# A change to a kernel

A Trainium2 kernel in Tile for eight cores. Each change is traced through the code before it is run; then its result is given, and at the end why.

## The inputs

From the reference program:

~~~python
D_MODEL = 2048
BATCH = 1
SEQ = 256
DEPTH = 2
DEC_BATCH = 1
DEC_SEQ = 512
PAST_LEN = 128
HEAD_DIM = 64
N_HEADS_TOTAL = D_MODEL // HEAD_DIM
H_C = N_HEADS_TOTAL // 4
H_A = (N_HEADS_TOTAL - H_C) // 2
H_B = N_HEADS_TOTAL - H_C - H_A
KV_A = H_A // 4
KV_B = H_B // 4
KV_C = H_C // 4
C_PATTERNS = ((128, 1), (512, 4), (2048, 16))
N_C_GROUPS = len(C_PATTERNS)
D_MIX = (H_A + H_B + H_C) * HEAD_DIM
BLOCK = 128
WIN_A = 128
GRID_W = 64
ROPE_THETA = 10000.0
T5_BUCKETS = 32
T5_MAX_DISTANCE = 1024
N_BIAS_HEADS = H_A + N_C_GROUPS * H_C
RMS_EPS = 1e-6
NEG_INF = -1e30
SPLIT_SIZES = (
    H_A * HEAD_DIM, KV_A * HEAD_DIM, KV_A * HEAD_DIM, H_A * HEAD_DIM,
    H_B * HEAD_DIM, KV_B * HEAD_DIM, KV_B * HEAD_DIM, H_B * HEAD_DIM,
    N_C_GROUPS * H_C * HEAD_DIM, N_C_GROUPS * KV_C * HEAD_DIM, N_C_GROUPS * KV_C * HEAD_DIM, H_C * HEAD_DIM,
)
D_IN_PROJ = sum(SPLIT_SIZES)
kernel_name = "hybrid_parallel_group_encoder"
_drawn_inputs = setup_float32
def setup_float32(seed: int = 0) -> dict:
    key = jax.random.key(0)
    ks = jax.random.split(key, 13)
    f32 = jnp.float32
    return {
        "x_prompt": jax.random.normal(ks[0], (BATCH, SEQ, D_MODEL), f32),
        "x_sample": jax.random.normal(ks[1], (DEC_BATCH, DEC_SEQ, D_MODEL), f32),
        "ln_g": 1.0 + 0.05 * jax.random.normal(ks[2], (DEPTH, D_MODEL), f32),
        "w_in": jax.random.normal(ks[3], (DEPTH, D_MODEL, D_IN_PROJ), f32) * D_MODEL ** -0.5,
        "q_norm_a": 1.0 + 0.05 * jax.random.normal(ks[4], (DEPTH, HEAD_DIM), f32),
        "k_norm_a": 1.0 + 0.05 * jax.random.normal(ks[5], (DEPTH, HEAD_DIM), f32),
        "sink_a": 0.5 * jax.random.normal(ks[6], (DEPTH, H_A), f32),
        "q_norm_b": 1.0 + 0.05 * jax.random.normal(ks[7], (DEPTH, HEAD_DIM), f32),
        "k_norm_b": 1.0 + 0.05 * jax.random.normal(ks[8], (DEPTH, HEAD_DIM), f32),
        "q_norm_c": 1.0 + 0.05 * jax.random.normal(ks[9], (DEPTH, HEAD_DIM), f32),
        "k_norm_c": 1.0 + 0.05 * jax.random.normal(ks[10], (DEPTH, HEAD_DIM), f32),
        "rel_bias": 0.1 * jax.random.normal(ks[11], (T5_BUCKETS, N_BIAS_HEADS), f32),
        "w_out": jax.random.normal(ks[12], (DEPTH, D_MIX, D_MODEL), f32) * D_MIX ** -0.5,
    }
def setup_float32(seed=0):
    import zlib
    import numpy as np
    out = dict(_drawn_inputs(seed))
    spreads = {}
    factors = {'ln_g': 6.004,
     'q_norm_a': 8.0,
     'k_norm_a': 8.0,
     'sink_a': 8.0,
     'q_norm_b': 8.0,
     'k_norm_b': 8.0,
     'q_norm_c': 8.0,
     'k_norm_c': 8.0,
     'rel_bias': 8.0}
    for name, (base, spread) in spreads.items():
        noise = np.random.default_rng([zlib.crc32(name.encode()), seed]).standard_normal(out[name].shape)
        drawn = base * np.exp(spread * noise) if base else spread * noise
        out[name] = jnp.asarray(drawn.astype(out[name].dtype))
    for name, factor in factors.items():
        out[name] = (out[name] * factor).astype(out[name].dtype)
    return out
def setup_inputs():
    return {k: jnp.asarray(v).astype(jnp.bfloat16) for k, v in setup_float32(0).items()}
~~~

## The kernel

This version passes the check below. Parts that the changes do not touch are left out, as marked.

~~~python
import contextlib
import math
import numpy as np
import ml_dtypes
import concourse.bass as bass
from concourse import mybir
dt = mybir.dt
ALU = mybir.AluOpType
ACTF = mybir.ActivationFunctionType
AX = mybir.AxisListType
F32, F32R, F16, BF = dt.float32, dt.float32r, dt.float16, dt.bfloat16
ALL = [list(range(8))]
EPS = 1e-6
NEG = -1e30
TOK = 768
NCH = 16
S_U2 = 1.0 / 64.0
S_MIX = 1.0 / 16.0
WT = 33
NW = 2 * WT + 1
def input_shard_spec():
    return {}
def _bucket(rel):
    half, me = 16, 8
    n = np.abs(rel)
    lr = np.log(np.maximum(n, 1).astype(np.float32) / np.float32(me)).astype(np.float32)
    lr = lr / np.float32(math.log(1024 / me))
    large = np.minimum(me + (lr * np.float32(half - me)).astype(np.int32), half - 1)
    return np.where(rel > 0, half, 0) + np.where(n < me, n, large)
def _onehot(cols, rows):
    out = np.zeros((rows, len(cols)), np.float32)
    for i, (rel, row) in enumerate(cols):
        out[_bucket(np.array([rel]))[0], i] = 1.0
        if row is not None:
            out[row, i] = 1.0
    return out
# ... lines 37 to 68 left out
    fl = np.zeros((8, 128, 8), np.float32)
# ... lines 70 to 89 left out
def kernel(tc, ins, outs):
    nc = tc.nc
    pid = nc.partition_id()
    def within(e, lo, hi_):
        return nc.s_assert_within(e, lo, hi_, skip_runtime_bounds_check_because="pid is in range(8)")
# ... lines 95 to 102 left out
    SB = tc.tile_pool(name="sb", bufs=1)
    UP = tc.tile_pool(name="up", bufs=1)
    ST = tc.tile_pool(name="st", bufs=1)
    WK = tc.tile_pool(name="wk", bufs=2)
    PB = tc.tile_pool(name="pb", bufs=5, space=bass.MemoryType.PSUM)
    PX = tc.tile_pool(name="px", bufs=3, space=bass.MemoryType.PSUM)
    DR = tc.tile_pool(name="dr", bufs=1, space=bass.MemoryType.DRAM)
    with SB as sb, UP as up, WK as wk, PB as pb, PX as px, DR as dr, contextlib.ExitStack() as es_:
        st = es_.enter_context(ST)
        nc.scalar.preload_act_table_set("natural_log_exp_and_others")
        id32 = sb.tile([128, 128], F32, name="id32", tag="id32")
        nc.sync.dma_start(out=id32[:], in_=cst["ident"][:, :])
        id16 = sb.tile([128, 128], F16, name="id16", tag="id16")
        idb = sb.tile([128, 128], BF, name="idb", tag="idb")
# ... lines 117 to 119 left out
        XR = ins["x_prompt"].rearrange("o (i a b) c -> b (o i) a c", a=2, b=2), ins["x_sample"].rearrange("o (i r) c -> (o i) r c", r=4)
        glr = sb.tile([16, 128], BF, name="glr", tag="glr")
        nc.scalar.dma_start(out=glr[:], in_=ins["ln_g"][0].rearrange("(t p) -> t p", p=128))
        xn = []
        for c in range(2):
            if c == 1:
                oh = sb.tile([34, 7 * NW], BF, name="oh", tag="kA")
                nc.sync.dma_start(out=oh[:], in_=cst["oh"][:, :])
                ohg = sb.tile([34, 385], BF, name="ohg", tag="kB")
                nc.sync.dma_start(out=ohg[:], in_=cst["ohg"][:, :])
            t = st.tile([128, 6, 1024], BF, name="xn", tag="xn", bufs=2)
# ... lines 131 to 135 left out
        flags = sb.tile([128, 8], F32, name="flags", tag="flags")
        nc.gpsimd.dma_start(out=flags[:], in_=cst["flags"][bass.ds(pid, 1), :, :].rearrange("o p f -> (o p) f"))
        rbs = sb.tile([34, 6], BF, name="rbs", tag="rbs")
# ... lines 139 to 143 left out
        jf = sb.tile([128, 128], BF, name="jf", tag="jf")
        nc.sync.dma_start(out=jf[:], in_=cst["flip"][:, :])
        bo32 = wk.tile([128, 128], F32, name="bo32", tag="bo32", bufs=1)
        nc.sync.dma_start(out=bo32[:], in_=cst["bones"][:, :])
        j16 = sb.tile([128, 128], F16, name="j16", tag="j16")
        nc.gpsimd.tensor_copy(out=j16[:], in_=jf[:])
        nt = sb.tile([14, 128], BF, name="nt", tag="nt")
# ... lines 151 to 153 left out
        pg = px.tile([128, 16], BF, name="pg", tag="aux")
        nc.tensor.transpose(pg[:], glr[:], idb[0:16, 0:16])
        glf = sb.tile([128, NCH], F32, name="glf", tag="glf")
        nc.vector.tensor_copy(out=glf[:], in_=pg[:])
        u1 = up.tile([128, NCH, TOK], F32R, name="u1", tag="u1", offset=0)
        ms4 = sb.tile([128, 6, 4], F32, name="ms4", tag="ms4")
        def xt_chunk(c):
            for k in range(4):
                kt = c * 4 + k
                if kt % 2:
                    ps = px.tile([128, TOK], BF, name="pst", tag="aux")
                else:
                    ps = pb.tile([128, TOK], BF, name="pst", tag="sc")
# ... lines 167 to 172 left out
        def xs_chunk(c):
            for b in range(6):
                if b % 3 == 1:
                    junk = st.tile([128, 512], BF, name="junkd", tag="junkd", bufs=2)
                    nc.vector.tensor_tensor_reduce(out=junk[:], in0=xn[c][:, b, :], in1=xn[c][:, b, :], scale=1.0, scalar=0.0, op0=ALU.mult, op1=ALU.add, accum_out=ms4[:, b, c:c + 1])
                else:
                    junk = st.tile([128, 512], BF, name="junka", tag="junka", bufs=2)
                    nc.scalar.activation(out=junk[:], in_=xn[c][:, b, :], func=ACTF.Square, accum_out=ms4[:, b, c:c + 1])
        xt_chunk(0)
        xt_chunk(1)
        rbf = sb.tile([34, 6], BF, name="rbf", tag="rbf")
        nc.vector.tensor_scalar(out=rbf[:, 0:3], in0=rbs[:, 0:3], scalar1=flags[0:34, 7:8], scalar2=None, op0=ALU.mult)
        nc.vector.tensor_scalar(out=rbf[:, 3:6], in0=rbs[:, 3:6], scalar1=-1.0, scalar2=None, op0=ALU.mult)
        ln = sb.tile([4, 7, 256], BF, name="ln", tag="tabp")
        nc.gpsimd.tensor_scalar(out=ln[:], in0=id32[0:4, 0:1].unsqueeze(2).to_broadcast([4, 7, 256]), scalar1=0.0, scalar2=flags[0:4, 6:7], op0=ALU.mult, op1=ALU.add)
        gln = sb.tile([2, 6, 256], BF, name="gln", tag="rb")
        nc.gpsimd.memset(gln[:], -NEG)
        pl = px.tile([4, 7 * NW], F32, name="pl", tag="aux")
        nc.tensor.matmul(pl[:], rbf[:, 0:4], oh[:], start=True, stop=True)
        nc.vector.tensor_copy(out=ln[:, :, 127 - WT:128 + WT], in_=pl[:].rearrange("p (d t) -> p d t", t=NW))
        pl2 = px.tile([2, 385], F32, name="pl2", tag="aux")
# ... lines 194 to 202 left out
        LD = dr.tile([4 * 1792 + 1536 + 512], BF, name="lines", tag="lines")
        qgain, kgain = [], []
        kty = within(jj - cj, 0, 1)
        def rope_load(l):
            out = []
            for nm, N, gains in (("k", 384, kgain), ("q", TOK, qgain)):
                for cs, g in (("cos", 0), ("sin", 1)):
                    P = 64 if nm == "q" else 128
                    if l == 0:
                        t = sb.tile([128, N], F32, name=f"rt{nm}{cs}{l}", tag=f"rt{nm}{cs}")
                        b = t
                    else:
                        t = sb.tile([128, 2 * N], F16, name=f"rt{nm}{cs}{l}", tag=f"rt{nm}{cs}")
                        b = wk.tile([128, TOK], F32, name="rtb", tag="w768")
                    src = cst[cs][bass.ds(kty, 1), :, bass.ds(half * 384, 384)] if nm == "k" else cst[cs][bass.ds(hi, 1), 0:64, :]
                    nc.sync.dma_start(out=b[:P, :N], in_=src.rearrange("o p t -> (o p) t"))
                    out.append((t, b, P, N, gains, l, g))
            return out
        w_in, w_out = ins["w_in"], ins["w_out"]
        def load_w(l, hook=None):
            W = w_in[l].rearrange("(t p) c -> p t c", p=128)
# ... lines 224 to 240 left out
            def ld(i, eng):
                t = sb.tile([128, NCH, 128], BF, name=f"w{l}_{i}", tag="w", bufs=5)
                for d0, c0, n in pieces[i]:
                    eng.dma_start(out=t[:, :, d0:d0 + n], in_=W[:, :, bass.ds(c0, n)])
                wts[i] = t
            wo = sb.tile([128, 8, 2, 256], BF, name=f"wo{l}", tag="wo")
            ab = w_out[l][0:1536, bass.ds(pid * 256, 256)].rearrange("(r s) c -> s r c", s=192)
            cc_ = w_out[l][1536:2048, bass.ds(pid * 256, 256)].rearrange("(r s) c -> s r c", s=64)
            def ld_rest(i):
                if i < 3:
                    ld((4, 5, 7)[i], nc.sync)
                else:
                    nc.sync.dma_start(out=wo[:, :, 0, :], in_=ab[0:128])
                    nc.sync.dma_start(out=wo[0:64, :, 1, :], in_=ab[128:192])
                    nc.sync.dma_start(out=wo[64:128, :, 1, :], in_=cc_)
            for i in (0, 1, 2):
                ld(i, nc.sync)
            if hook is not None:
                hook()
            ld(3, nc.sync)
            ld(6, nc.sync)
            if l:
                for i in range(4):
                    ld_rest(i)
            return wts, wo, ld_rest
        TABS = []
        SKB = []
        RT = []
        def load_tables():
            RT.append(rope_load(0))
            with nc.allow_non_contiguous_dma(reason="small"):
                for l in range(2):
                    sk = sb.tile([128, 3], BF, name=f"skb{l}", tag=f"skb{l}")
                    nc.sync.dma_start(out=sk[:], in_=ins["sink_a"][l:l + 1, bass.ds(rem * 3, 3)].to_broadcast([128, 3]))
                    SKB.append(sk)
            nc.sync.dma_start(out=LD[0:4 * 1792].rearrange("(p l) -> p l", p=4), in_=ln[:].rearrange("p d t -> p (d t)"))
            for k in range(2):
                nc.sync.dma_start(out=LD[7168 + 768 * k:7168 + 768 * k + 768].rearrange("(p l) -> p l", p=1), in_=gln[k:k + 1, 3 * k:3 * k + 3, :].rearrange("p d t -> p (d t)"))
            def win(o, P, D, J):
                v = LD[o:o + D * 256].rearrange("(o d j) -> o d j", o=1, j=256)[:, :, 0:J]
                a = list(list(x) for x in v.ap)
                return bass.AP(v.tensor, v.offset, [[1, P]] + a[1:])
            tab = sb.tile([128, 28, 128], BF, name="tab", tag="tab")
            nc.sync.dma_start(out=tab[:], in_=win(0, 128, 28, 128))
            tp = sb.tile([128, 28, 64], BF, name="tabp", tag="tabp")
            tg = sb.tile([128, 4, 128], BF, name="tg", tag="tg")
            nc.sync.dma_start(out=tg[:], in_=win(7168 + 256, 128, 4, 128))
            tgp = sb.tile([128, 5, 64], BF, name="tgp", tag="tgp")
            for rl in range(2):
                ps_ = slice((1 - rl) * 64, (1 - rl) * 64 + 64)
                nc.sync.dma_start(out=tgp[ps_, :, :], in_=win(7168 + (1 - rl) * 256 + 64, 64, 5, 64))
            TABS.extend([tab, tp, tg, tgp])
        weights = load_w(0, load_tables)
        bones = sb.tile([128, 128], F32R, name="bones", tag="bones")
        nc.vector.tensor_copy(out=bones[:], in_=bo32[:])
        ones32 = sb.tile([128, 128], F32, name="ones32", tag="ones32")
        nc.vector.memset(ones32[:], 1.0)
        onesr = sb.tile([128, 128], F32R, name="onesr", tag="onesr")
        nc.vector.tensor_copy(out=onesr[:], in_=ones32[:])
        ones_s = sb.tile([128, 128], F32R, name="ones_s", tag="ones_s")
        nc.vector.tensor_scalar(out=ones_s[:], in0=ones32[:], scalar1=1.0 / (16 * 2048), scalar2=None, op0=ALU.mult)
        pn = px.tile([128, 14], BF, name="pn", tag="aux")
        nc.tensor.transpose(pn[:], nt[:], idb[0:14, 0:14])
        nvf = sb.tile([128, 14], F32, name="nvf", tag="nvf")
        nc.vector.tensor_copy(out=nvf[:], in_=pn[:])
        def load_sinks():
            with nc.allow_non_contiguous_dma(reason="small"):
                for l in range(2):
                    sk = SKB[l]
                    s2 = sb.tile([128, 3], F32, name=f"sk{l}", tag=f"sk{l}")
                    nc.vector.tensor_scalar(out=s2[:], in0=sk[:], scalar1=flags[:, 0:1], scalar2=flags[:, 2:3], op0=ALU.mult, op1=ALU.add)
                    s3 = sb.tile([128, 3], F32, name=f"nsk{l}", tag=f"nsk{l}")
                    nc.vector.tensor_scalar(out=s3[:], in0=s2[:], scalar1=-1.0, scalar2=None, op0=ALU.mult)
                    sinks.append((s2, s3))
            gl2f = sb.tile([128, 2], F32, name="gl2f", tag="gl2f")
            nc.vector.tensor_scalar(out=gl2f[:], in0=nvf[:, 12:14], scalar1=S_U2, scalar2=None, op0=ALU.mult)
            return gl2f
        sinks = []
        SWAP = [(i + 16) % 32 for i in range(32)]
        for l in range(2):
            nv = {n: nvf[:, 2 * i + l:2 * i + l + 1] for i, n in enumerate(("ka", "kb", "kc", "qa", "qb", "qc"))}
            ga = sb.tile([128, 2], F32, name=f"qg{l}", tag=f"qg{l}")
            t1 = wk.tile([128, 2], F32, name="t1", tag="tiny")
# ... lines 324 to 329 left out
            ka = sb.tile([128, 2], F32, name=f"kg{l}", tag=f"kg{l}")
            t3 = wk.tile([128, 3], F32, name="t3", tag="tiny3")
# ... lines 332 to 336 left out
        def rope_scale(l, loaded, which):
            for t, b, P, N, gains, l_, gi in loaded[2 * which:2 * which + 2]:
                g = gains[l_][:, gi:gi + 1]
                nc.scalar.activation(out=t[:P, 0:N], in_=b[:P, :N], func=ACTF.Copy, scale=g[:P, :])
        def stats(pss, s):
            eb = sb.tile([1, TOK], F32R, name="epsb", tag="epsb")
            epb = sb.tile([128, 1], F32, name="epb", tag="epb")
            nc.vector.memset(epb[:], EPS * s * s)
            rb = sb.tile([128, TOK], F32, name="rb", tag="rb")
            for ps, a, b in pss:
                nc.vector.tensor_scalar(out=eb[:, a:b], in0=ps[0:1, :b - a], scalar1=EPS, scalar2=EPS * s * s, op0=ALU.add, op1=ALU.mult)
                nc.scalar.activation(out=rb[:, a:b], in_=ps[:, :b - a], func=ACTF.Ln, scale=s * s, bias=epb[:])
            nc.scalar.activation(out=rb[:], in_=rb[:], func=ACTF.Exp, scale=-0.5)
            return eb, rb
        def stats0():
            ms = sb.tile([128, 6], F32, name="ms", tag="ms")
            nc.vector.reduce_sum(out=ms[:], in_=ms4[:], axis=AX.X)
            dg = wk.tile([128, 6, 128], F32R, name="dg", tag="sqr")
            for b in range(6):
                nc.vector.tensor_scalar(out=dg[:, b, :], in0=id32[:], scalar1=ms[:, b:b + 1], scalar2=1.0 / 2048, op0=ALU.mult, op1=ALU.mult)
            pss = []
            for a, b in ((0, 256), (256, TOK)):
                ps = px.tile([128, 512], F32, name="msb", tag="aux")
                nc.tensor.matmul(ps[:, :b - a], onesr[:], dg[:, a // 128:b // 128, :].rearrange("p b t -> p (b t)"), start=True, stop=True)
                pss.append((ps, a, b))
            return pss, 1.0
        es_.close()
        es_.__enter__()
        late = es_.enter_context(tc.tile_pool(name="late", bufs=1, reuse_waits="tile"))
        xres = sb.tile([128, 2, TOK], F32, name="xres", tag="xres")
        def load_res():
            xo = wk.tile([128, 6, 256], BF, name="xo", tag="rr")
            cs = bass.ds(pid * 256, 256)
            for b in range(2):
                nc.sync.dma_start(out=xo[b * 64:b * 64 + 64, 0:2, :], in_=XR[0][b][:, :, cs])
            nc.sync.dma_start(out=xo[:, 2:6, :], in_=XR[1][:, :, cs])
            for t in range(2):
                ps = px.tile([128, TOK], BF, name="pst", tag="aux")
                for b in range(6):
                    nc.tensor.transpose(ps[:, b * 128:(b + 1) * 128], xo[:, b, t * 128:(t + 1) * 128], idb[:])
                nc.vector.tensor_copy(out=xres[:, t, :], in_=ps[:])
        def casts(l, wt, eng):
            if l:
                return lambda kt: wt[:, kt, :]
            wr = []
            for q in range(4):
                t = wk.tile([128, 4, 128], F32R, name="wr", tag="wr", bufs=5)
                eng.tensor_copy(out=t[:], in_=wt[:, q * 4:q * 4 + 4, :])
                wr.append(t)
            return lambda kt: wr[kt // 4][:, kt % 4, :]
        def mm_kv(lw, u, k0=0, k1=NCH, acc=None):
            if acc is None:
                acc = pb.tile([128, 512], F32, name="acc", tag="sc")
            for kt in range(k0, k1):
                nc.tensor.matmul(acc[:, 0:384], lw(kt), u[:, kt, bass.ds(half * 384, 384)], start=kt == 0, stop=kt == NCH - 1)
            return acc
        def proj(l, wt, u, eng, lw=None):
            if lw is None:
                lw = casts(l, wt, eng)
            for a, b in ((256, TOK), (0, 256)):
                acc = pb.tile([128, 512], F32, name="acc", tag="sc")
                for kt in range(NCH):
                    nc.tensor.matmul(acc[:, :b - a], lw(kt), u[:, kt, a:b], start=kt == 0, stop=kt == NCH - 1)
                    if kt in ((5, 10) if a else (7,)):
                        yield None
                yield (acc[:, :b - a], a, b)
        def chain(gens):
            prev = None
            for g in gens:
                for _ in range(5):
                    if prev is not None:
                        next(prev, None)
                    next(g)
                    yield
                if prev is not None:
                    drain(prev)
                prev = g
            for _ in prev:
                yield
        def drain(g):
            for _ in g:
                pass
        def rev(ap):
            v = ap.rearrange("p (b c) -> p b c", c=128)
            a = [list(x) for x in v.ap]
            a[-1][0] = -1
            return bass.AP(v.tensor, v.offset + 127, a)
        def normed_g(l, pieces, ebrow, cosg, sing, dst, teng):
            N, P = TOK, 64
            RD = F32 if l == 0 else F16
            sq = wk.tile([128, TOK], F32R, name="sq", tag="sqr")
            raw = wk.tile([128, TOK], RD, name="raw", tag="w768")
            r = wk.tile([128, TOK], F32, name="r", tag="rr")
            def ssq(a, b):
                ps = px.tile([128, 512], F32, name="pss", tag="aux")
                nc.tensor.matmul(ps[:, :b - a], bones[:], sq[:, a:b], start=True, stop=False)
                nc.tensor.matmul(ps[:, :b - a], onesr[0:1, :], ebrow(a, b), start=False, stop=True)
                nc.scalar.activation(out=r[:, a:b], in_=ps[:, :b - a], func=ACTF.Ln)
# ... lines 435 to 447 left out
            r2 = r if l == 0 else wk.tile([128, TOK], F16, name="r2", tag="rr")
            t1 = wk.tile([128, TOK], RD, name="t1q", tag="w768")
            teng.tensor_tensor(out=t1[:P, :N], in0=raw[:P, :N], in1=cosg[:P, :N], op=ALU.mult)
            sh = wk.tile([128, TOK], RD, name="sh", tag="sqr")
# ... lines 452 to 461 left out
        TPC = []
        def layer(l, u, weights, get_stats, rts):
            wts, wo, ld_rest = weights
            hsl = bass.ds(half * 384, 384)
            KD = F32 if l == 0 else F16
            QD = F32R if l == 0 else F16
            ckg, skg, cqg, sqg = [x[0] for x in rts]
            kA = sb.tile([128, 384], KD, name=f"kA{l}", tag="kA")
            kB = sb.tile([64, 384], KD, name=f"kB{l}", tag="kB")
            vA = sb.tile([128, 384], F16, name=f"vA{l}", tag="vA")
            vB = sb.tile([128, 384], F16, name=f"vB{l}", tag="vB")
            qt = [late.tile([128, TOK], QD, name=f"qt{i}_{l}", tag=f"qt{i}") for i in range(3)]
            sg = [late.tile([128, TOK], F16, name=f"sg{i}_{l}", tag=f"sg{i}") for i in range(2)]
            def do_q(i, ceng, teng, lw=None):
                return normed_g(l, proj(l, wts[3 + i], u, ceng, lw), lambda a, b: eb[0:1, a:b], cqg, sqg, qt[i][:], teng)
            def do_g(i, ceng):
                gr = wk.tile([128, TOK], F16, name="gr", tag="w768")
                for piece in proj(l, wts[6 + i], u, ceng):
                    if piece is not None:
                        ps, a, b = piece
                        nc.vector.tensor_tensor(out=gr[:, a:b], in0=ps, in1=rb[:, a:b], op=ALU.mult)
                    yield
                gc = wk.tile([128, TOK], F16, name="gc", tag="w768")
                nc.vector.tensor_scalar(out=gc[:], in0=gr[:], scalar1=-40.0, scalar2=None, op0=ALU.max)
                yield
                ge = wk.tile([128, TOK], F32, name="ge", tag="rr")
                nc.scalar.activation(out=ge[:], in_=gc[:], func=ACTF.Exp, scale=-1.0)
                nc.scalar.activation(out=ge[:], in_=ge[:], func=ACTF.Ln, bias=1.0)
                gs = wk.tile([128, TOK], F16, name="gs", tag="rr")
                nc.scalar.activation(out=gs[:], in_=ge[:], func=ACTF.Exp, scale=-1.0)
                yield
                nc.vector.tensor_tensor(out=sg[i][:], in0=gr[:], in1=gs[:], op=ALU.mult)
                yield
            kd = dr.tile([8, 192, 384], KD, name=f"kd{l}", tag=f"kd{l}")
            vall = late.tile([128, 8, 576], F16, name=f"vall{l}", tag="vall")
            ET = mybir.EngineType
            with tc.collective(replica_groups=ALL, shared_outs=[kd[:], vall[:]], sems=2) as cc:
                with tc.manual_schedule(engines={ET.PE, ET.DVE, ET.Activation, ET.Pool}):
                    lws = [casts(l, wts[i], nc.gpsimd) for i in (0, 1, 2, 3)]
                    a0 = mm_kv(lws[0], u)[:, 0:384]
                    a1 = mm_kv(lws[1], u)[:, 0:384]
# ... lines 503 to 505 left out
                    def kv_in(acc):
                        sq = wk.tile([128, TOK], F32R, name="sq", tag="sqr")
                        raw = wk.tile([128, TOK], KD, name="raw", tag="w768")
                        nc.scalar.activation(out=sq[:, 0:384], in_=acc, func=ACTF.Square)
                        nc.scalar.copy(out=raw[:, 0:384], in_=acc)
                        return sq, raw
                    def kv_rope(raw, P):
                        t1 = wk.tile([128, TOK], KD, name="t1q", tag="w768")
                        nc.vector.tensor_tensor(out=t1[:P, 0:384], in0=raw[:P, 0:384], in1=ckg[:P, 0:384], op=ALU.mult)
                        sh = wk.tile([128, TOK], KD, name="sh", tag="sqr")
                        nc.vector.stream_shuffle(out=sh[:P, 0:384], in_=raw[:P, 0:384], mask=SWAP)
                        nc.vector.tensor_tensor(out=sh[:P, 0:384], in0=sh[:P, 0:384], in1=skg[:P, 0:384], op=ALU.mult)
                        nc.vector.tensor_tensor(out=t1[:P, 0:384], in0=t1[:P, 0:384], in1=sh[:P, 0:384], op=ALU.add)
                        return t1
                    def kv_ssq(sq):
                        ps = px.tile([128, 512], F32, name="pss", tag="aux")
                        nc.tensor.matmul(ps[:, 0:384], bones[:], sq[:, 0:384], start=True, stop=False)
                        nc.tensor.matmul(ps[:, 0:384], onesr[0:1, :], eb[0:1, hsl], start=False, stop=True)
                        r = wk.tile([128, TOK], F32, name="r", tag="rr")
                        nc.scalar.activation(out=r[:, 0:384], in_=ps[:, 0:384], func=ACTF.Ln)
                        r2 = r if l == 0 else wk.tile([128, TOK], F16, name="r2", tag="rr")
                        nc.scalar.activation(out=r2[:, 0:384], in_=r[:, 0:384], func=ACTF.Exp, scale=-0.5)
                        return r2
                    sq0, raw0 = kv_in(a0)
                    eb, rb = stats(pss, s_u)
                    rbk = wk.tile([128, 384], F32, name="rbk", tag="rbk", bufs=1)
                    nc.scalar.copy(out=rbk[:], in_=rb[:, hsl])
                    a2 = mm_kv(lws[2], u, 0, 8)
                    r0 = kv_ssq(sq0)
                    a2 = mm_kv(lws[2], u, 8, NCH, a2)[:, 0:384]
                    t0 = kv_rope(raw0, 128)
                    nc.vector.tensor_tensor(out=kA[:], in0=t0[:, 0:384], in1=r0[:, 0:384], op=ALU.mult)
                    n = cc.remote_dma_broadcast_einops(kd[:, 0:128, :], kA[:], remote_sem=cc.sems[0], repeat="R p c -> S R p c")
                    sq1, raw1 = kv_in(a1)
                    q0g = do_q(0, None, nc.vector, lws[3])
                    next(q0g)
                    r1 = kv_ssq(sq1)
                    nc.vector.tensor_tensor(out=vB[64:128, :], in0=raw1[64:128, 0:384], in1=rbk[64:128, :], op=ALU.mult)
                    t1 = kv_rope(raw1, 64)
                    nc.vector.tensor_tensor(out=kB[:], in0=t1[:64, 0:384], in1=r1[:64, 0:384], op=ALU.mult)
                    n += cc.remote_dma_broadcast_einops(kd[:, 128:192, :], kB[:], remote_sem=cc.sems[0], repeat="R p c -> S R p c")
                    nc.vector.tensor_tensor(out=vA[:], in0=a2, in1=rbk[:], op=ALU.mult)
# ... lines 548 to 551 left out
                    vs = sb.tile([128, 3, 192], F16, name=f"vs{l}", tag="vs")
                    pv = px.tile([128, 3, 192], F16, name="pv", tag="aux")
# ... lines 554 to 558 left out
                    next(q0g)
                    next(q0g)
                    g0g = do_g(0, nc.vector)
                    for _ in range(5):
                        next(q0g, None)
                        next(g0g)
                    drain(q0g)
                    drain(g0g)
                cc.wait_inc(cc.sems[0], n, acquire=[kd[:]])
                cc.wait_inc(cc.sems[1], nv_, acquire=[vall[:]])
            ktt = late.tile([128, 3, TOK], QD, name=f"kt_{l}", tag="kt")
            kt = [ktt[:, i, :] for i in range(3)]
            V = late.tile([128, 6, 6, 64], F16, name=f"V{l}", tag="V")
            KB = ktt[:].bitcast(F32) if l == 0 else ktt[:]
            sdc = hi * 2 + 4
            for i in range(3):
                x64 = within((rem * 3 + i) // 4, 0, 2) * 64
                nc.sync.dma_start(out=KB[0:64, i, :].rearrange("p (h t) -> p h t", h=2), in_=kd[bass.ds(hi * 2, 2), bass.ds(x64, 64), :].rearrange("h r t -> r h t"))
            for h_ in range(2):
                lk = nc.sync.dma_start(out=KB[64:128, :, h_ * 384:h_ * 384 + 384], in_=kd[bass.ds(sdc + h_, 1), :, :].rearrange("o (x r) t -> r (o x) t", x=3))
            if l == 0:
                with tc.issue_after(lk.ins if hasattr(lk, "ins") else lk):
                    for i in range(4):
                        ld_rest(i)
            for h_ in range(2):
                for i in range(3):
                    x64 = within((rem * 3 + i) // 4, 0, 2) * 64
                    vsrc = vall[:, bass.ds(hi * 2 + h_, 1), :].rearrange("p o (b c) -> p (o b) c", c=192)
                    nc.gpsimd.tensor_copy(out=V[:, h_ * 3:h_ * 3 + 3, i, :], in_=vsrc[:, :, bass.ds(x64, 64)])
                vsrc = vall[:, bass.ds(sdc + h_, 1), :].rearrange("p o (b c d) -> p (o b) c d", c=3, d=64)
                nc.gpsimd.tensor_copy(out=V[:, h_ * 3:h_ * 3 + 3, 3:6, :], in_=vsrc)
            if l == 0:
                gl2f_.append(load_sinks())
            ev = [0]
            tab, tabp, tg, tgp = TABS
            class Unit:
                def __init__(self, nq, pw, strips, nkb, vmap, ph, mt, qc0, snk, mix, post=None):
                    self.a = (nq, pw, strips, nkb, vmap, ph, mt, qc0, snk, mix)
                    self.post = post
                def A(self):
                    nq, pw, strips, nkb, vmap, ph, mt, qc0, snk, mix = self.a
                    self.p = wk.tile([128, 1024], F16, name="p", tag="p", bufs=4)
                    self.den = wk.tile([128, 2], F32, name="den", tag="den", bufs=8)
                    self.nm = wk.tile([128, 2], F32, name="nm", tag="nm", bufs=8)
                    self.same = sum(len(x[2]) for x in strips) != nq
                    if self.same:
                        m0 = wk.tile([128, 2], F32, name="m0", tag="m0", bufs=8)
                    exps = []
                    gi = 0
                    for si, (mms, bias, groups) in enumerate(strips):
                        s = pb.tile([128, 512], F32, name="s", tag="sc")
# ... lines 610 to 627 left out
                    if snk is not None:
                        self.es = wk.tile([128, 2], F32, name="es", tag="es", bufs=8)
                        nc.scalar.activation(out=self.es[:, 0:nq], in_=self.nm[:, 0:nq], func=ACTF.Exp, bias=snk[0])
                def C(self):
                    nq, pw, strips, nkb, vmap, ph, mt, qc0, snk, mix = self.a
                    den = self.den
                    if snk is not None:
                        nc.vector.tensor_tensor(out=den[:, :nq], in0=den[:, :nq], in1=self.es[:, :nq], op=ALU.add)
                    elif self.same:
                        nc.vector.tensor_tensor(out=den[:, 0:1], in0=den[:, 0:1], in1=den[:, 1:2], op=ALU.add)
                    ri = wk.tile([128, 2], F32, name="ri", tag="ri", bufs=8)
                    nc.vector.reciprocal(out=ri[:, :nq], in_=den[:, :nq])
                    self.dg = wk.tile([128, 2, 128], F16, name="dgh", tag="dgh", bufs=3)
                    for jq in range(nq):
                        nc.vector.tensor_scalar(out=self.dg[:, jq, :], in0=j16[:], scalar1=ri[:, jq:jq + 1], scalar2=None, op0=ALU.mult)
                def D(self):
                    nq, pw, strips, nkb, vmap, ph, mt, qc0, snk, mix = self.a
                    Q = nq * 128
                    p, dg = self.p, self.dg
                    self.pt = wk.tile([128, 6, 256], F16, name="pt", tag="pt", bufs=2)
                    per = 512 // Q
                    for k0 in range(0, nkb, per):
                        kn = min(per, nkb - k0)
                        pp = px.tile([128, 512], F32, name="pp", tag="aux")
                        for k in range(kn):
                            for jq in range(nq):
                                nc.tensor.matmul(pp[:, k * Q + jq * 128:k * Q + jq * 128 + 128], p[:, jq * pw + (k0 + k) * 128:jq * pw + (k0 + k) * 128 + 128], dg[:, jq, :], start=True, stop=True)
                        dst = self.pt[:, k0:k0 + kn, 0:Q]
                        src = pp[:, 0:kn * Q].rearrange("p (k q) -> p k q", q=Q)
                        ev[0] += 1
                        if ev[0] % 3 == 0:
                            nc.vector.tensor_copy(out=dst, in_=src)
                        else:
                            nc.scalar.copy(out=dst, in_=src)
                def E(self):
                    nq, pw, strips, nkb, vmap, ph, mt, qc0, snk, mix = self.a
                    Q = nq * 128
                    y = px.tile([128, 256], F32, name="y", tag="aux")
                    nmm = len(vmap)
                    for m, (k, blk, slot, q0, q1) in enumerate(vmap):
                        nc.tensor.matmul(y[ph:ph + 64, q0:q1], V[:, blk, slot, :], self.pt[:, k, q0:q1], start=m == 0, stop=m == nmm - 1)
                    mc = qc0 - 256 if qc0 >= 256 else qc0
                    nc.vector.scalar_tensor_tensor(out=mix[ph:ph + 64, mt, mc:mc + Q], in0=y[ph:ph + 64, 0:Q], scalar=S_MIX, in1=sg[mt][ph:ph + 64, qc0:qc0 + Q], op0=ALU.mult, op1=ALU.mult)
                    if self.post is not None:
                        self.post()
            def run_units(units, t0, t1, filler, nf):
                n = len(units)
                with tc.manual_schedule(engines={mybir.EngineType.PE, mybir.EngineType.DVE, mybir.EngineType.Activation}):
                    for t in range(t0, t1):
                        if t < n:
                            units[t].A()
                        if 0 <= t - 1 < n:
                            units[t - 1].C()
                        if 0 <= t - 3 < n:
                            units[t - 3].E()
                        if 0 <= t - 2 < n:
                            units[t - 2].D()
                        for _ in range(nf):
                            next(filler, None)
            fl = lambda ap: ap.rearrange("p a b -> p (a b)")
            TB = lambda i, r: fl(tab[:, 7 * i + 3 - r:7 * i + 7 - r, :])
            TP = lambda i, b: fl(tabp[:, 7 * i + 2 - 2 * b:7 * i + 6 - 2 * b, :])
            SK = lambda i: (sinks[l][0][:, i:i + 1], sinks[l][1][:, i:i + 1])
            def ab_s(i):
                return [
                    Unit(2, 512, [([(0, 512, 2 + r, i, 256)], [TB(i, r)], [(r - 2 * pr, 0, 512, (r - 2 * pr) * 512)]) for r in (2 * pr, 2 * pr + 1)], 4,
                         [(k, 2 + k, i, 0, 256) for k in range(4)], (i % 2) * 64, i // 2, 256 + pr * 256, SK(i), mixS) for pr in range(2)]
            def ab_p(i):
                return Unit(2, 256, [([(b * 256, 256, b, i, 0) for b in range(2)], [TP(i, b) for b in range(2)], [(b, b * 256, 256, b * 256) for b in range(2)])], 2,
                     [(k, k, i, 0, 256) for k in range(2)], (i % 2) * 64, i // 2, 0, SK(i), mixP)
            def c_s(r, post=None):
                return Unit(1, 768, [([(0, 512, 2 + r, 3, 256)], [TB(3, r)], [(0, 0, 512, 0)]),
                                     ([(g * 128, 128, 2 + r, 4 + g, 256 + r * 128) for g in range(2)], [tg[:, 0:4:3, :]], [(0, 0, 256, 512)])], 6,
                     [(k, 2 + k, 3, 0, 128) for k in range(4)] + [(4 + g, 2 + r, 4 + g, 0, 128) for g in range(2)], 64, 1, 256 + r * 128, None, mixS, post)
            def c_p(post=None):
                return Unit(2, 512, [([(0, 256, b, 3, 0)] + [(256 + g * 128, 128, b, 4 + g, b * 128) for g in range(2)], [TPC[b][:]], [(b, 0, 512, b * 512)]) for b in range(2)], 4,
                            [(0, 0, 3, 0, 256), (1, 1, 3, 0, 256)] + [(2 + g, b, 4 + g, b * 128, b * 128 + 128) for g in range(2) for b in range(2)], 64, 1, 0, None, mixP, post)
            mixS = late.tile([128, 2, 512], F16, name=f"mixS{l}", tag="mixS")
            mixP = late.tile([128, 2, 256], F16, name=f"mixP{l}", tag="mixP")
            if l == 0:
                nc.gpsimd.tensor_copy(out=tabp[64:128, 0:27, :], in_=tab[64:128, 1:28, 0:64])
                nc.gpsimd.tensor_copy(out=tabp[0:64], in_=tab[0:64, :, 64:128])
                for b in range(2):
                    t = sb.tile([128, 512], BF, name=f"tpc{b}", tag=f"tpc{b}")
                    nc.gpsimd.tensor_copy(out=t[:, 0:256], in_=TP(3, b))
                    for g in range(2):
                        nc.gpsimd.tensor_copy(out=t[:, 256 + g * 128:384 + g * 128], in_=fl(tgp[:, 3 * g:3 * g + 2, :]))
                    TPC.append(t)
            mall = up.tile([128, 8, 2, TOK], F16, name=f"mall{l}", tag=f"mall{l}", offset=0)
            box = []
            cnt = []
            def send(k):
                def f():
                    cc = box[0]
                    out, src = ((mall[:, :, 0, 256:TOK], mixS[:, 0, :]), (mall[:, :, 1, 256:TOK], mixS[:, 1, :]), (mall[:, :, :, 0:256], mixP[:]))[k]
                    pat = "R p t -> S p R t" if k < 2 else "R p a t -> S p R a t"
                    cnt.append(cc.remote_dma_broadcast_einops(out, src, remote_sem=cc.sems[k], repeat=pat))
                return f
            units = ab_s(0) + [ab_p(0)] + ab_s(1) + [ab_p(1)] + ab_s(2) + [c_s(r, send(1) if r == 3 else None) for r in range(4)] + [ab_p(2), c_p(send(2))]
            te = nc.gpsimd if l == 0 else nc.vector
            f = chain([do_q(1, nc.gpsimd, te), do_q(2, nc.gpsimd, te), do_g(1, nc.gpsimd)])
            run_units(units, 0, 8, f, 3)
            with tc.manual_schedule(engines={mybir.EngineType.PE, mybir.EngineType.DVE, mybir.EngineType.Activation}):
                drain(f)
            with tc.collective(replica_groups=ALL, shared_outs=[mall[:]], sems=3) as cc:
                box.append(cc)
                units[5].post = send(0)
                run_units(units, 8, len(units) + 3, None, 0)
                cc.wait_inc(cc.sems[0], cnt[0], acquire=[mall[:, :, 0, 256:TOK]])
                cc.wait_inc(cc.sems[1], cnt[1], acquire=[mall[:, :, 1, 256:TOK]])
                cc.wait_inc(cc.sems[2], cnt[2], acquire=[mall[:, :, :, 0:256]])
            return wo, mall
        wo, mall = layer(0, u1, weights, stats0, RT[0])
        load_res()
        rts1 = rope_load(1)
        rope_scale(1, rts1, 0)
        rope_scale(1, rts1, 1)
        weights1 = load_w(1)
        u2 = up.tile([128, 8, 2, TOK], F16, name="u2", tag="u2", offset=24576)
        pall = wk.tile([128, TOK], F32, name="pall", tag="w768")
        with tc.collective(replica_groups=ALL, shared_outs=[u2[:], pall[:]], sems=2) as cc:
            ns = []
            for pi, (c0, c1, mx_) in enumerate(((256, TOK, "mixS"), (0, 256, "mixP"))):
                N = c1 - c0
                u2l = late.tile([128, 2, N], F16, name=f"u2l{pi}", tag=mx_)
                sqs = []
                for t in range(2):
                    acc = pb.tile([128, 512], F32, name="acc", tag="sc")
# ... lines 756 to 759 left out
                    sq = wk.tile([128, TOK], F32R, name="sq", tag="sqr")
                    nc.gpsimd.tensor_tensor(out=sq[:, :N], in0=xres[:, t, c0:c1], in1=xres[:, t, c0:c1], op=ALU.mult)
                    sqs.append(sq)
                part = wk.tile([16, 512], F32, name="part", tag="rr")
                ps = px.tile([128, 512], F32, name="pss", tag="aux")
# ... lines 765 to 772 left out
        def stats1():
            pallr = wk.tile([128, TOK], F32R, name="pallr", tag="sqr")
            nc.vector.tensor_copy(out=pallr[:], in_=pall[:])
            pss = []
            for a, b in ((256, TOK), (0, 256)):
                ps = px.tile([128, 512], F32, name="msb", tag="aux")
                nc.tensor.matmul(ps[:, :b - a], ones_s[:], pallr[:, a:b], start=True, stop=True)
                pss.append((ps, a, b))
            return pss, S_U2
        wo, mall = layer(1, u2[:].rearrange("p r a t -> p (r a) t"), weights1, stats1, rts1)
        oall = up.tile([128, 8, 6, 256], BF, name="oall", tag="oall", offset=24576)
        os_ = outs[0].rearrange("o (i r) c -> r (o i) c", r=4), outs[1].rearrange("o (i r) c -> r (o i) c", r=4)
        xf = late.tile([128, 6, 256], BF, name="xf", tag="kt")
        with tc.collective(replica_groups=ALL, shared_outs=[oall[:]], sems=6) as cc:
            ns = []
            for b in (2, 3, 4, 5, 0, 1):
                ps = px.tile([128, 256], F32, name="pso", tag="aux")
                for k in range(16):
                    nc.tensor.matmul(ps[:], mall[:, k // 2, k % 2, b * 128:(b + 1) * 128], wo[:, k // 2, k % 2, :], start=k == 0, stop=k == 15)
                xt = px.tile([128, 256], F32, name="xt", tag="aux")
                for t in range(2):
                    nc.tensor.transpose(xt[:, t * 128:(t + 1) * 128], xres[:, t, b * 128:(b + 1) * 128], id32[:])
                xs_ = wk.tile([128, 256], F32, name="xs_", tag="rr")
# ... lines 796 to 808 left out
~~~

## The check

Each version is built for the chip and then run in the instruction-level simulator with its race detector on. The run must end, and the outputs must be finite and agree with the reference within bounds. A version can fail by a data race, a semaphore race, a deadlock, NaN or inf, wrong values, a read of memory that it has not written, or a refusal by the build. The simulator fills memory that was never written with NaN and refuses most reads of bytes that still belong to an earlier tile. Tile gives a tile its slot at its first write; tiles of one tag take their slots in the order in which the code first writes them, while other ready work may be reordered; a deadlock over slots is found when the kernel is built. The race detector takes semaphore waits and drains, with what follows from them, as order. Queue order serves between TensorE's matmuls and transposes, except in the row-tile case below; on another engine it does not order a compute instruction's write after an earlier compute instruction's read, whatever the distance. It also counts as data races, when nothing orders them, two engines on one PSUM bank and 32-partition quadrant, reads included; two matmuls from different row tiles of one tiling mode into one bank and quadrant; and two Pool instructions in which different Q7 cores both read or both write the same 16 partitions, the cores being counted from each operand's start partition. A wait on an engine's compute instruction covers its earlier compute instructions. Most reads of SBUF or PSUM bytes last written under another tensor's name are refused, padding included.

## Change 1, to the kernel above

~~~diff
--- before.py
+++ after.py
@@ -1,4 +1,5 @@
 import contextlib
+import itertools
 import math
 import numpy as np
 import ml_dtypes
@@ -201,6 +202,7 @@
         xs_chunk(2)
         xs_chunk(3)
         LD = dr.tile([4 * 1792 + 1536 + 512], BF, name="lines", tag="lines")
+        RT = []
         qgain, kgain = [], []
         kty = within(jj - cj, 0, 1)
         def rope_load(l):
@@ -256,8 +258,10 @@
             for i in (0, 1, 2):
                 ld(i, nc.sync)
             if hook is not None:
+                RT.append(rope_load(0))
+            ld(3, nc.sync)
+            if hook is not None:
                 hook()
-            ld(3, nc.sync)
             ld(6, nc.sync)
             if l:
                 for i in range(4):
@@ -265,9 +269,7 @@
             return wts, wo, ld_rest
         TABS = []
         SKB = []
-        RT = []
         def load_tables():
-            RT.append(rope_load(0))
             with nc.allow_non_contiguous_dma(reason="small"):
                 for l in range(2):
                     sk = sb.tile([128, 3], BF, name=f"skb{l}", tag=f"skb{l}")
@@ -492,6 +494,10 @@
                 yield
                 nc.vector.tensor_tensor(out=sg[i][:], in0=gr[:], in1=gs[:], op=ALU.mult)
                 yield
+            tab, tabp, tg, tgp = TABS
+            fl = lambda ap: ap.rearrange("p a b -> p (a b)")
+            TB = lambda i, r: fl(tab[:, 7 * i + 3 - r:7 * i + 7 - r, :])
+            TP = lambda i, b: fl(tabp[:, 7 * i + 2 - 2 * b:7 * i + 6 - 2 * b, :])
             kd = dr.tile([8, 192, 384], KD, name=f"kd{l}", tag=f"kd{l}")
             vall = late.tile([128, 8, 576], F16, name=f"vall{l}", tag="vall")
             ET = mybir.EngineType
@@ -538,8 +544,8 @@
                     n = cc.remote_dma_broadcast_einops(kd[:, 0:128, :], kA[:], remote_sem=cc.sems[0], repeat="R p c -> S R p c")
                     sq1, raw1 = kv_in(a1)
                     q0g = do_q(0, None, nc.vector, lws[3])
+                    r1 = kv_ssq(sq1)
                     next(q0g)
-                    r1 = kv_ssq(sq1)
                     nc.vector.tensor_tensor(out=vB[64:128, :], in0=raw1[64:128, 0:384], in1=rbk[64:128, :], op=ALU.mult)
                     t1 = kv_rope(raw1, 64)
                     nc.vector.tensor_tensor(out=kB[:], in0=t1[:64, 0:384], in1=r1[:64, 0:384], op=ALU.mult)
@@ -556,6 +562,15 @@
                         nc.tensor.transpose(pv[:, b, 128:192], vB[64:128, b * 128:(b + 1) * 128], id16[64:128, 64:128])
                     nc.vector.tensor_copy(out=vs[:], in_=pv[:])
                     nv_ = cc.remote_dma_broadcast_einops(vall[:], vs[:].rearrange("p a b -> p (a b)"), remote_sem=cc.sems[1], repeat="R p c -> S p R c")
+                    if l == 0:
+                        nc.gpsimd.tensor_copy(out=tabp[64:128, 0:27, :], in_=tab[64:128, 1:28, 0:64])
+                        nc.gpsimd.tensor_copy(out=tabp[0:64], in_=tab[0:64, :, 64:128])
+                        for b in range(2):
+                            t = sb.tile([128, 512], BF, name=f"tpc{b}", tag=f"tpc{b}")
+                            nc.gpsimd.tensor_copy(out=t[:, 0:256], in_=TP(3, b))
+                            for g in range(2):
+                                nc.gpsimd.tensor_copy(out=t[:, 256 + g * 128:384 + g * 128], in_=fl(tgp[:, 3 * g:3 * g + 2, :]))
+                            TPC.append(t)
                     next(q0g)
                     next(q0g)
                     g0g = do_g(0, nc.vector)
@@ -563,7 +578,6 @@
                         next(q0g, None)
                         next(g0g)
                     drain(q0g)
-                    drain(g0g)
                 cc.wait_inc(cc.sems[0], n, acquire=[kd[:]])
                 cc.wait_inc(cc.sems[1], nv_, acquire=[vall[:]])
             ktt = late.tile([128, 3, TOK], QD, name=f"kt_{l}", tag="kt")
@@ -590,7 +604,6 @@
             if l == 0:
                 gl2f_.append(load_sinks())
             ev = [0]
-            tab, tabp, tg, tgp = TABS
             class Unit:
                 def __init__(self, nq, pw, strips, nkb, vmap, ph, mt, qc0, snk, mix, post=None):
                     self.a = (nq, pw, strips, nkb, vmap, ph, mt, qc0, snk, mix)
@@ -682,11 +695,8 @@
                             units[t - 3].E()
                         if 0 <= t - 2 < n:
                             units[t - 2].D()
-                        for _ in range(nf):
+                        for _ in range(nf[t - t0]):
                             next(filler, None)
-            fl = lambda ap: ap.rearrange("p a b -> p (a b)")
-            TB = lambda i, r: fl(tab[:, 7 * i + 3 - r:7 * i + 7 - r, :])
-            TP = lambda i, b: fl(tabp[:, 7 * i + 2 - 2 * b:7 * i + 6 - 2 * b, :])
             SK = lambda i: (sinks[l][0][:, i:i + 1], sinks[l][1][:, i:i + 1])
             def ab_s(i):
                 return [
@@ -704,15 +714,6 @@
                             [(0, 0, 3, 0, 256), (1, 1, 3, 0, 256)] + [(2 + g, b, 4 + g, b * 128, b * 128 + 128) for g in range(2) for b in range(2)], 64, 1, 0, None, mixP, post)
             mixS = late.tile([128, 2, 512], F16, name=f"mixS{l}", tag="mixS")
             mixP = late.tile([128, 2, 256], F16, name=f"mixP{l}", tag="mixP")
-            if l == 0:
-                nc.gpsimd.tensor_copy(out=tabp[64:128, 0:27, :], in_=tab[64:128, 1:28, 0:64])
-                nc.gpsimd.tensor_copy(out=tabp[0:64], in_=tab[0:64, :, 64:128])
-                for b in range(2):
-                    t = sb.tile([128, 512], BF, name=f"tpc{b}", tag=f"tpc{b}")
-                    nc.gpsimd.tensor_copy(out=t[:, 0:256], in_=TP(3, b))
-                    for g in range(2):
-                        nc.gpsimd.tensor_copy(out=t[:, 256 + g * 128:384 + g * 128], in_=fl(tgp[:, 3 * g:3 * g + 2, :]))
-                    TPC.append(t)
             mall = up.tile([128, 8, 2, TOK], F16, name=f"mall{l}", tag=f"mall{l}", offset=0)
             box = []
             cnt = []
@@ -725,14 +726,14 @@
                 return f
             units = ab_s(0) + [ab_p(0)] + ab_s(1) + [ab_p(1)] + ab_s(2) + [c_s(r, send(1) if r == 3 else None) for r in range(4)] + [ab_p(2), c_p(send(2))]
             te = nc.gpsimd if l == 0 else nc.vector
-            f = chain([do_q(1, nc.gpsimd, te), do_q(2, nc.gpsimd, te), do_g(1, nc.gpsimd)])
-            run_units(units, 0, 8, f, 3)
+            f = itertools.chain(g0g, chain([do_q(1, nc.gpsimd, te), do_q(2, nc.gpsimd, te), do_g(1, nc.gpsimd)]))
+            run_units(units, 0, 8, f, (6, 4, 3, 3, 3, 3, 3, 3))
             with tc.manual_schedule(engines={mybir.EngineType.PE, mybir.EngineType.DVE, mybir.EngineType.Activation}):
                 drain(f)
             with tc.collective(replica_groups=ALL, shared_outs=[mall[:]], sems=3) as cc:
                 box.append(cc)
                 units[5].post = send(0)
-                run_units(units, 8, len(units) + 3, None, 0)
+                run_units(units, 8, len(units) + 3, None, (0,) * 16)
                 cc.wait_inc(cc.sems[0], cnt[0], acquire=[mall[:, :, 0, 256:TOK]])
                 cc.wait_inc(cc.sems[1], cnt[1], acquire=[mall[:, :, 1, 256:TOK]])
                 cc.wait_inc(cc.sems[2], cnt[2], acquire=[mall[:, :, :, 0:256]])
~~~

### Trace

1. Hunks in the diff's order.
 - `import itertools`: a name only.
 - `RT = []` moves above `rope_load`.
 - `load_w`: `RT.append(rope_load(0))`, then `ld(3, nc.sync)`, then `hook()`. This touches sync-queue order, tag `w` (bufs=5) and the rope tags.
 - `load_tables` loses its rope line.
 - `tab, tabp, tg, tgp = TABS`, `fl`, `TB`, `TP` move up in `layer`.
 - `r1 = kv_ssq(sq1)` now precedes the first `next(q0g)`: PE/ACT order, tags `aux`, `rr`, `sc`.
 - The tabp/tpc Pool copies move into the first collective, after the `vs` broadcast: tags `tabp`, `tpc0`, `tpc1`.
 - `drain(g0g)` goes; its tail is chained into `f`: tags `w768`, `rr`, `sg0`.
 - `nf` becomes a tuple indexed by `t - t0`.

2. Names. `RT` is bound before `weights = load_w(0, load_tables)` runs, and `rope_load` is defined earlier. `load_w(1)` has `hook=None`, so nothing is appended twice and `RT[0]` is the layer-0 list. `TABS.extend([tab, tp, tg, tgp])` runs inside that first `load_w`, before `layer(0, ...)`, so the early unpacking sees four tiles. `TP` reads `tabp` and `fl` from `layer`'s scope, both bound above its use.

3. Can the sync queue now block itself in `load_w(0)`? The order is ld 0, 1, 2, rope loads, ld 3, table loads, ld 6. Tag `w` has five slots and pieces 0, 1, 2, 3, 6 take all five in the same first-write order as before. `ld(3)` waits for no release. The table DMAs wait for `ln` and `gln`, which come from DVE/Pool/PE code emitted earlier and not dependent on `ld(3)` or `ld(6)`. No cycle arises. Part of `load_w` is left out, but the printed calls fix this order.

4. `kv_ssq(sq1)` before the q0 projection. PE now runs: a0, a1, the two `msb` matmuls of the stats, a2 (kt 0 to 7), ssq of sq0, a2 (kt 8 to 15), ssq of sq1, then six q0 matmuls. Does the ssq wait for anything behind it on PE?
 - `sq1` is written by ACT from `a1`. Tag `sqr` has two slots: sq0, then `sh` of `kv_rope(raw0)`, then sq1, which needs sq0's release by the first ssq, earlier on PE.
 - `raw1` needs a `w768` slot after raw0 and t1q; raw0 is released by DVE in `kv_rope(raw0, 128)`, which needs raw0, `ckg`, `skg` and a `sqr` slot for `sh`.
 - Its bank is an `aux` slot after msb, msb, pss (three); the first msb is released by `stats`, emitted earlier.
 - `eb` comes from `stats` as well.
 None of these lies behind it on PE.

5. Does the swap reorder first writes within a tag? The first `next(q0g)` reaches proj's `yield None` at kt=5, since `a=256` selects `(5, 10)`; up to there proj has only issued matmuls into an `sc` bank. The body around the pieces is partly left out, but no Square or Ln on q0 can occur before a whole piece exists. In `rr`, layer 0 goes r0, r1, then q0's r; layer 1 goes r, r2, r, r2. The last r2 needs the first r2 released by the DVE multiply into kA, which waits on nothing later. `sc` holds a0, a1, a2 and q0's acc: four of five.

6. Pool copies in the collective. Who writes their inputs before the read?
 - `tab` and `tgp` arrive by the DMAs in `load_tables`. `tgp` has rows 64 to 127 from rl=0 and 0 to 63 from rl=1: complete.
 - `tabp` shares its one slot with `ln`, whose last reader is the DMA to `LD[0:7168]`; the slot waits for that DMA, emitted far earlier.
 - Rows 64 to 127 get blocks 0 to 26, rows 0 to 63 get all 28. `TP(3, b)` reads 23 to 26 for b=0 and 21 to 24 for b=1. Block 27 of the upper half stays unread: `TP(i, b)` tops out at 7·3+5=26.
 - Tpc columns: 256 + 128 + 128 = 512, all written. `tgp[:, 0:2]` and `[:, 3:5]` lie within five blocks.
 Every copy is SBUF to SBUF, so Pool's ban from PSUM is not met.

7. Neighbours on Pool. The copies follow the `casts` for pieces 0 to 3 and precede the V copies. The Trainium skill warns that consecutive Pool instructions do not order the Q7 cores. `tabp[64:128]` starts at partition 64, so by the check's counting its cores differ from those that read the same rows in `t[:, 0:256]`'s copy. That is a dependency through tile `tabp`, and Tile issues the wait for it. The two tpc copies read `tabp` with identical full-partition mappings, and likewise `tgp`.

8. Could Pool's fixed order deadlock? The block names `ET.Pool` in `manual_schedule`. Apart from earlier Pool instructions, the copies wait for table DMAs only, which wait for nothing in the layer. Casts of g0 use `nc.vector`, and q0's casts precede the copies. Pool proceeds to the V copies after `wait_inc`.

9. The tail of g0g. `do_g` yields 3 times for the (256, 768) half (kt 5, kt 10, piece) and 2 for (0, 256) (kt 7, piece): five. The loop calls `next(g0g)` five times, so both `gr` pieces are written and both PSUM accumulators read before the collective ends. Left over: gc; ge/gs; sg.
 `drain(q0g)` still runs before them. Does anything take `w768` or `rr` between gr and gc? The code between is kt/V loads, the `ld_rest` weight loads, `load_sinks` (sb tags), and `units[0].A`, whose visible tiles are p, den, nm, s, es; some lines of A are left out. `chain(...)` starts do_q(1) only when g0g is exhausted. So first-write order in the two tags remains gr, gc and ge, gs, then do_q(1)'s tiles.

10. Fill counts. At t=0, nf=6: nexts 1 to 3 emit gc, ge/gs, `sg[0]`; the fourth finds g0g ended and `itertools.chain` goes on to do_q(1). At t=1 there are 4, then 3 each. `sg[0]` is first read in `units[0].E()` at t=3, after its write at t=0, with Tile's dependency between them.
 Unit count: 2+1+2+1+2+4+2=14. ab_s(1) are units 3 and 4, ab_p(1) is 5, and ab_s(2) is 6 and 7. Does q1 arrive in time? Unit 3's A is at t=3. Filler nexts before it: 6+4+3=13, minus 3 for g0g, leaving 10; the old count was 9. Later trips keep that lead of one: before t=6, 22-3=19 against 18. Thus q1 and q2 are emitted no later than before. `sg[1]` is written by the 18th call that reaches the q chain, at t=5, so `drain(f)` finds nothing left.

11. Second `run_units`: t from 8 to 16 is nine trips, indices 0 to 8 of a 16-long tuple of zeros; `next(None)` is never reached. The first call has exactly eight trips and eight entries.

12. Moving the tail past `wait_inc`: the tail touches neither kd nor vall, and `n`, `nv_` and semaphore targets are unchanged. `mall` at offset 0 overlies u1, but all reads of u1 by g0 finished in the five nexts, and the `mall` collective opens after `drain(f)`. In layer 1 the tail uses ACT and DVE alike, both named in `run_units`' schedule.

13. Weighing. No fault was found. The riskiest access is the multiply in `E` reading `sg[0]`, whose write was deferred; the t=0 count of 6 puts that write before t=3. Next is the early `tabp` write over `ln`'s slot, closed by the `LD` DMA issued in `load_tables`. The residual doubt lies in the left-out lines of `normed_g` and `A`. The forecast is that it passes.

Verdict before the run: it passes the check (chance of passing: 85 in 100).

### Result

The version passed the check.

## Why change 1 passed

A near version read memory that it had not written, or went out of bounds:

~~~text
concourse.bass_interp.WorkerFailure: Worker process crashed during simulation: 1 (exit code 1), 2 (exit code 1), 3 (exit code 1), 4 (exit code 1), 5 (exit code 1), 6 (exit code 1), 7 (exit code 1), 8 (exit code 1)
Worker 1 raised RuntimeError: Attempt to read data for sbuf tensor qt1_0_451 (id: 85) accessed memory that's potentially conflicting with
- xn_130 (line 131, id: 10)
(The other workers' errors are in this exception's `raised`, and on stderr.)
~~~

From that version to this one:

~~~diff
--- before.py
+++ after.py
@@ -696,5 +696,5 @@
                         if 0 <= t - 2 < n:
                             units[t - 2].D()
-                        for _ in range(nf):
+                        for _ in range(nf[t - t0]):
                             next(filler, None)
             SK = lambda i: (sinks[l][0][:, i:i + 1], sinks[l][1][:, i:i + 1])
@@ -728,5 +728,5 @@
             te = nc.gpsimd if l == 0 else nc.vector
             f = itertools.chain(g0g, chain([do_q(1, nc.gpsimd, te), do_q(2, nc.gpsimd, te), do_g(1, nc.gpsimd)]))
-            run_units(units, 0, 8, f, 3)
+            run_units(units, 0, 8, f, (6, 4, 3, 3, 3, 3, 3, 3))
             with tc.manual_schedule(engines={mybir.EngineType.PE, mybir.EngineType.DVE, mybir.EngineType.Activation}):
                 drain(f)
@@ -734,5 +734,5 @@
                 box.append(cc)
                 units[5].post = send(0)
-                run_units(units, 8, len(units) + 3, None, 0)
+                run_units(units, 8, len(units) + 3, None, (0,) * 16)
                 cc.wait_inc(cc.sems[0], cnt[0], acquire=[mall[:, :, 0, 256:TOK]])
                 cc.wait_inc(cc.sems[1], cnt[1], acquire=[mall[:, :, 1, 256:TOK]])
~~~

The easiest place to break is `units[3].A()`, by its head index the first reader of `qt[1]` (`ab_s(1)` gives units 3 and 4, emitted at t=3 and t=4). Program order must put q1's write before that read. Chaining `g0g` first puts its three leftover steps (gc, ge/gs, `sg[0]`) ahead of `do_q(1)`, so the first three filler calls no longer advance q1.

`run_units(units, 0, 8, f, (6, 4, 3, 3, 3, 3, 3, 3))` with `range(nf[t - t0])` pays for them: 6+4+3=13 calls before t=3, of which 10 reach the q chain, against 9 in the passing kernel.

The near version kept `nf` at 3: 9 calls, 6 for the q chain. Its message says a read of `qt1_0_451` met bytes still belonging to `xn_130`. That fits a read emitted before any write of `qt[1]`, since Tile gives a tile its slot at first write; `late` replaces the closed `st` pool that held `xn`. The message does not name the reading instruction; unit 3's score matmul is likely, its lines being left out. `qt[2]` at t=6 has 22-3=19 calls against 18.

On a chip. No chip run of this version is shown, and a pass in the simulator leaves that open.

The trace in hindsight. The forecast was right. Step 10 decided it: 13 calls minus 3 leave 10 against the old 9, and 19 against 18 before t=6; both recount correctly. One claim of step 13 is false, its ranking of the risks: "The riskiest access is the multiply in `E` reading `sg[0]`", with "the t=0 count of 6" as its protection. Three calls at t=0 already write `sg[0]`, and the near version had three; the access that broke there was of `qt[1]`. How many calls q1 needs rests on the left-out lines of `normed_g`; step 10 closes this by comparison with the passing kernel. The result settles the slot-order doubts of steps 4, 5 and 9 and the Pool placement of steps 6 to 8 for the checker.

To carry over. When leftover steps are chained in front of a generator that fills a fixed per-trip budget, count the calls that still reach each producer before the trip that first reads its tile, and compare them with the passing count.
